# A change to a kernel

A Trainium2 kernel in Tile. Each change is traced through the code before it is run; then its result is given, and at the end why.

## The inputs

From the reference program:

~~~python
D_MODEL = 2048
BATCH = 1
SEQ = 512
DEPTH = 1
PLE_DIM = 256
A_HEADS = 16
A_KV_GROUPS = 4
A_REP = A_HEADS // A_KV_GROUPS
HEAD_DIM = 64
A_WIDTH = A_HEADS * HEAD_DIM
A_KV_WIDTH = A_KV_GROUPS * HEAD_DIM
CMP_LEN = 32
CMP_STRIDE = 16
CMP_RATIO = CMP_LEN // CMP_STRIDE
SEL_BLOCK = 64
SEL_TOP_N = 16
WINDOW = 512
Q_BLOCK = 128
FORCE_BONUS = 1000.0
B_WIDTH = D_MODEL // 2
B_GROUPS = 8
B_GROUP_DIM = B_WIDTH // B_GROUPS
B_CHUNK = 128
N_BRANCHES = 2
NEG = -1e30
EPS = 1e-6
IN_SPLITS = [A_WIDTH,
             6 * A_KV_WIDTH,
             3 * A_HEADS,
             A_WIDTH,
             2 * B_WIDTH,
             B_WIDTH,
             N_BRANCHES * D_MODEL]
IN_WIDTH = int(sum(IN_SPLITS))
SPLIT_IDX = [int(c) for c in np.cumsum(IN_SPLITS)[:-1]]
kernel_name = "hybrid_nsa_gmlp_gated_block"
_drawn_inputs = setup_inputs
def setup_inputs(seed: int = 0) -> dict:
    key = jax.random.key(seed)
    ks = jax.random.split(key, 24)
    f32 = jnp.float32
    nrm = lambda k, shape, sc: jax.random.normal(k, shape, f32) * sc
    L = DEPTH
    return {
        "x": nrm(ks[0], (BATCH, SEQ, D_MODEL), 1.0),
        "p": nrm(ks[1], (DEPTH, BATCH, SEQ, PLE_DIM), 1.0),
        "norm_g": 1.0 + nrm(ks[2], (L, D_MODEL), 0.05),
        "w_in": nrm(ks[3], (L, D_MODEL, IN_WIDTH), D_MODEL ** -0.5),
        "cmp_pe_k": nrm(ks[4], (L, CMP_LEN, HEAD_DIM), 0.1),
        "cmp_w1_k": nrm(ks[5], (L, CMP_LEN, HEAD_DIM, HEAD_DIM), (CMP_LEN * HEAD_DIM) ** -0.5),
        "cmp_w2_k": nrm(ks[6], (L, HEAD_DIM, HEAD_DIM), HEAD_DIM ** -0.5),
        "cmp_pe_v": nrm(ks[7], (L, CMP_LEN, HEAD_DIM), 0.1),
        "cmp_w1_v": nrm(ks[8], (L, CMP_LEN, HEAD_DIM, HEAD_DIM), (CMP_LEN * HEAD_DIM) ** -0.5),
        "cmp_w2_v": nrm(ks[9], (L, HEAD_DIM, HEAD_DIM), HEAD_DIM ** -0.5),
        "ln_v_g": 1.0 + nrm(ks[10], (L, B_WIDTH), 0.05),
        "ln_v_b": nrm(ks[11], (L, B_WIDTH), 0.02),
        "sgu_w": nrm(ks[12], (L, B_GROUPS, B_CHUNK, B_CHUNK), B_CHUNK ** -0.5),
        "sgu_b": 1.0 + nrm(ks[13], (L, B_GROUPS, B_CHUNK), 0.05),
        "w_up_a": nrm(ks[14], (L, A_WIDTH, D_MODEL), A_WIDTH ** -0.5),
        "w_up_b": nrm(ks[15], (L, B_WIDTH, D_MODEL), B_WIDTH ** -0.5),
        "w_out": nrm(ks[16], (L, D_MODEL, D_MODEL), D_MODEL ** -0.5),
        "w_ple": nrm(ks[17], (L, PLE_DIM, D_MODEL), PLE_DIM ** -0.5),
        "w_ple_gate": nrm(ks[18], (L, D_MODEL, D_MODEL), D_MODEL ** -0.5),
        "final_g": 1.0 + nrm(ks[19], (D_MODEL,), 0.05),
    }
def setup_inputs(seed=0):
    import zlib
    import numpy as np
    out = dict(_drawn_inputs(seed))
    spreads = {}
    factors = {'norm_g': 2.693,
     'cmp_pe_k': 8.0,
     'cmp_w1_k': 4.451,
     'cmp_w2_k': 4.421,
     'cmp_pe_v': 21.044,
     'ln_v_g': 8.0,
     'ln_v_b': 33.621,
     'sgu_b': 6.026}
    for name, (base, spread) in spreads.items():
        noise = np.random.default_rng([zlib.crc32(name.encode()), seed]).standard_normal(out[name].shape)
        drawn = base * np.exp(spread * noise) if base else spread * noise
        out[name] = __import__('jax').numpy.asarray(drawn.astype(out[name].dtype))
    for name, factor in factors.items():
        out[name] = (out[name] * factor).astype(out[name].dtype)
    return out
~~~

## The kernel

This version passes the check below. Parts that the changes do not touch are left out, as marked.

~~~python
import math
from collections import deque
from contextlib import ExitStack
from functools import partial
import numpy as np
import concourse.bass as bass
import concourse.tile as tile
from concourse import mybir
from concourse._compat import with_exitstack
from concourse.masks import make_identity
F32 = mybir.dt.float32
F32R = mybir.dt.float32r
# ... lines 13 to 17 left out
P = 128
S = 512
D = 2048
TT = S // P
KT = D // P
HEADS = 16
GROUPS = 4
HD = 64
NCMP = 32
EPS = 1e-6
MASKED = -3.0e32
C_Q, C_KV, C_G, C_ZA, C_UV, C_ZB, C_M = 0, 1024, 2560, 2608, 3632, 5680, 6704
SLOPE = [float(v) for v in np.power(
    np.float32(2.0), -8.0 * np.arange(1, HEADS + 1, dtype=np.float32) / HEADS).astype(np.float32)]
class Job:
    def __init__(self, name, kind, w, c0, cols, kt, act, evac, banks=None, tail=0, c2=None,
                 pairs=("15", "63", "7", "24"), after=None, made=None, order=None):
        self.name, self.kind, self.w, self.c0, self.cols, self.kt = name, kind, w, c0, cols, kt
        self.pairs, self.after, self.made, self.order = pairs, after, made, order
# ... lines 37 to 48 left out
def products(job):
    return [(p, j) for pair in job.pairs for j in range(job.kt // 4) for p in pair]
# ... lines 51 to 53 left out
def kernel_body(ctx: ExitStack, tc: tile.TileContext, x, p, norm_g, w_in,
# ... lines 55 to 59 left out
    norm_g, w_in, ln_g, ln_b, sgu_w, sgu_b = norm_g[0], w_in[0], ln_g[0], ln_b[0], sgu_w[0], sgu_b[0]
# ... lines 61 to 64 left out
    stream = ctx.enter_context(tc.tile_pool(name="stream", bufs=3))
    acts = ctx.enter_context(tc.tile_pool(name="acts", bufs=1))
    psum = ctx.enter_context(tc.tile_pool(name="psum", bufs=2, space=PSUM))
    def bank(kind, name):
        return psum.tile([P, 512], F32, tag=kind, name=name)
# ... lines 70 to 83 left out
    actp = ctx.enter_context(tc.tile_pool(name="actp", bufs=1, side="right"))
# ... lines 85 to 111 left out
    def high(hi, src, scale=None):
# ... lines 113 to 116 left out
    def low(hi, lo, src, scale=None):
# ... lines 118 to 122 left out
    def split(hi, lo, src, scale=None, later=False):
        high(hi, src, scale)
        if later:
            deferred.append(lambda: low(hi, lo, src, scale))
        else:
            low(hi, lo, src, scale)
    lo_t, hi_t = slice(0, 256), slice(256, 512)
    jobs, subs, loads = [], [], []
    background = deque()
    rings = {"raw": 3, "b11": 4, "b12": 4, "more": 4}
    ring_loads = {tag: [] for tag in rings}
    last_sub, before = [], []
    def add_load(tag, src, n, cols):
        r = ring_loads[tag]
        before.append(r[-rings[tag]] if len(r) >= rings[tag] else None)
        r.append(len(loads))
        loads.append((tag, src, n, cols))
        last_sub.append(None)
        return len(loads) - 1
    def weights(job, k, n, c0):
        if job.order:
            k = job.order[k]
        return job.w[k * P:(k + n) * P, c0:c0 + job.cols].rearrange("(k p) c -> p k c", p=P)
    def add_job(job):
        jobs.append(job)
        if job.kind == "S":
# ... lines 149 to 158 stand in the diff
            for pair in job.pairs:
                for j in range(half // 2):
                    for p in pair:
                        for tag in NEEDS[p]:
                            tag = job.b(p) if tag is None else tag
                            if (tag, j) not in ld:
                                r, c = rows[tag[:3]]
                                ld[tag, j] = add_load(tag if r == 0 else "raw",
# ... lines 167 to 172 left out
        first = 0
# ... lines 174 to 180 left out
    raw, parts = {}, {}
    state = {"loads": 0, "sum": 0, "high": 0, "low": 0, "ahead": 0, "more": 1, "pops": 2, "due": 0}
    def load_to(i):
        while state["loads"] <= min(i, len(loads) - 1):
            tag, src, n, cols = loads[state["loads"]]
            if tag == "raw":
                t = stream.tile([P, n, cols], F32, tag="raw", name="raw")
# ... lines 188 to 201 left out
    quad = {}
    def open_quad(*names):
        for name in names:
            st = quad["x" + name] = ExitStack()
            quad[name] = st.enter_context(tc.tile_pool(name="quad_" + name, bufs=1))
    def close_quad(*names):
        for name in names:
            quad.pop("x" + name).close()
            del quad[name]
    def sum_to(i):
# ... lines 212 to 218 stand in the diff
                       "7": ("b11", "b12", "b11"), "4": ("b12", "b21", "b12")}[p]
            nc.vector.tensor_tensor(out=b[o], in0=b[x], in1=b[y], op=ALU.subtract)
# ... lines 221 to 227 stand in the diff
    def split_to(i, more=1):
        while state["high"] < len(subs):
            h = state["high"]
            job, k, n, ld = subs[h]
            if h > (i if job.kind == "S" else i + more):
                break
            sum_to(h)
            if job.kind == "S":
# ... lines 236 to 245 left out
        while state["low"] <= min(i, len(subs) - 1):
            job, k, n, ld = subs[state["low"]]
# ... lines 248 to 264 left out
    def gemm():
        si = 0
        for job in jobs:
            if job.kind == "S":
                sets = {}
                quad["spare"] = "g"
                half = job.kt // 2
# ... lines 272 to 380 left out
        def f(ps):
            st = [stream.tile([P, S], F32R, tag=tag, name="kw" + tag, bufs=n) for tag, n in (("hi", 4), ("lo", 3))]
            split(*st, ps)
            store_keys(st, 1, a)
        return f
    mix = {}
    def mtile(tag, shape, dtype, name):
        return mix["pool"].tile(shape, dtype, tag=tag, name=name, bufs=2 if tag == "v" else 1)
    def evac_vw(ps):
        w = {}
        def part(t):
            def f():
                o = (quad["pool"].tile([P, GROUPS, 2 * HD], F32R, tag="hs", name="vw", bufs=3) if t > 1 else
                     mtile("v", [P, GROUPS, 2 * HD], F32R, "vw"))
                if t == 2:
                    w["g"] = mtile("g1", [P, TT, 48], F32, "gates")
                split(o[:, :, 0:HD], o[:, :, HD:], ps[t][:, :256].rearrange("p (g d) -> p g d", g=GROUPS), later=True)
                nc.scalar.activation(w["g"][:, t], ps[t][:, 256:304], AF.Tanh, scale=0.5)
                deferred.append(lambda: nc.gpsimd.dma_start(v_dram[:, 1, t], o))
            return f
# ... lines 401 to 411 stand in the diff
                h = 2 * ft + hh
                sc = 0.125 / SLOPE[h]
                if ft == 0:
                    q = quad["pool"].tile([P, S], F32R, tag="hs", name="q", bufs=3) if hh else mtile("g0", [P, S], F32R, "q")
                elif ft == 1:
                    q = stream.tile([P, S], F32R, tag="hi", name="q", bufs=4)
                else:
                    q = new_q(h)
# ... lines 420 to 454 left out
    dram = ctx.enter_context(tc.tile_pool(name="dram", bufs=1, space=bass.MemoryType.DRAM))
    spill = dram.tile([S, D], F32, name="spill")
    ob_dram = dram.tile([P, 2, 8, S], F32R, name="ob_d")
    s3_dram = dram.tile([P, 2, 8, 256], F32R, name="s3_d")
    x12_dram = dram.tile([P, 2, 8, 256], F32R, name="x12_d")
# ... lines 460 to 472 stand in the diff
        def f(ps):
            o = pl_in["out"][:, cg]
            for t in ((0, 1, 2, 3), (2, 3, 0, 1))[cg % 4 == 2]:
                if "dddd dddd aaaa adad".split()[cg][t] == "a":
                    nc.scalar.copy(o[:, t], ps[t])
                else:
                    nc.vector.tensor_copy(o[:, t], ps[t])
# ... lines 480 to 482 left out
    for cg in range(4):
        job = Job(f"pl{cg}", "N", w_ple, 512 * cg, 512, 2, lambda k: (pl_in["h"][:, k], pl_in["l"][:, k]),
                  evac_ple(cg), (xs, ys)[cg % 2])
# ... lines 486 to 498 left out
    def block(t, c):
        return slice(t * P, t * P + P), slice(c, c + 512)
    def later(f):
        deferred.append(lambda: deferred.append(f))
    def part_act(p, k, t):
# ... lines 504 to 507 left out
        if p == "7":
# ... lines 509 to 515 stand in the diff
                tag, pool, bufs = {"1": ("s1", quad["pool"], 2), "5": ("hi", stream, 4), "6": ("lo", stream, 3)}[p]
                keep[p] = [pool.tile([P, 512], F32, tag=tag, name="keep" + p, bufs=bufs) for _ in range(2)]
                for t in range(2):
                    nc.scalar.copy(keep[p][t], ps[t])
            elif p in "372":
                other, row, c = {"3": ("6", 0, 512), "7": ("5", 2, 512), "2": ("1", 0, 0)}[p]
                for t in range(2):
                    o = place(row + t, c) if place else keep[other][t]
                    if minus and c:
# ... lines 525 to 527 left out
                        nc.vector.tensor_tensor(out=o, in0=ps[t], in1=keep[other][t], op=ALU.add)
                    later(lambda o=o, t=t: final(row + t, c, o, o))
# ... lines 530 to 536 stand in the diff
    def final_vn(t, c, o, src):
        nc.scalar.activation(o, src, AF.Gelu_apprx_tanh)
        def rest():
            nc.vector.bn_stats(bst[:, t, c // 512], o)
            nc.gpsimd.dma_start(vn_dram[block(t, c)], o)
        later(rest)
    def final_zb(t, c, o, src):
        g = mix["pool"].tile([P, 512], F32, tag="v", name="g", bufs=2)
        nc.scalar.activation(g, src, AF.Tanh, scale=0.5)
# ... lines 546 to 550 left out
    def block_job(n, w, c, evac, kt=KT, act=part_act, **kw):
        add_job(Job(n, "S", w, c, 512, kt, act, evac, tuple(turns[0]), **kw))
        turns.rotate(-1)
# ... lines 554 to 561 left out
    for n, c, final in (("u", C_UV, final_u), ("vn", C_UV + 1024, final_vn), ("zb", C_ZB, final_zb)):
# ... lines 563 to 571 left out
        return (oa_slot[p][:, i, k, t * P:t * P + P] for i in range(2))
    gate_dram = [dram.tile([S, D], F32, name=f"gate{n}") for n in range(2)]
# ... lines 574 to 580 stand in the diff
            for q in range(2):
                for i, a in enumerate((act_h, act_l)):
                    nc.gpsimd.dma_start(a(slice(4 * q, 4 * q + 4), hi_t), x12_dram[:, i, 4 * q:4 * q + 4])
        elif j == 3 and p in "56":
            nc.gpsimd.dma_start(*((ob_h, key_dram[0]) if p == "5" else (ob_l, key_dram[1])))
        elif (p, j) == ("2", 0):
            first_places()
        elif (p, j) == ("4", 0):
# ... lines 589 to 605 stand in the diff
    up_tiles = {}
    def nothing():
        pass
# ... lines 609 to 617 stand in the diff
                                       op0=ALU.add, op1=ALU.mult)
    def final_ub(i):
        def f(t, c, o, src):
            cg = i + c // 256
            gated(o, 1, cg, t, src)
            later(lambda: nc.gpsimd.dma_start(y_dram[block(t, 512 * cg)], o))
        return f
    def place_ua(i):
# ... lines 626 to 632 stand in the diff
        def f(t, c, o, src):
            cg = i + c // 256
            gated(o, 0, cg, t, src)
            later(lambda: nc.gpsimd.dma_start(o, y_dram[block(t, 512 * cg)], accum_op=ALU.add))
# ... lines 637 to 653 stand in the diff
        add_job(Job(name, "S", w, 0, 512, 8, act, evac, banks, made=made,
                    after=lambda p, j: after_up.get((name, p, j), nothing)()))
    made = make("ub", w_up_b)
    for i in range(2):
        up_job(f"ub{i}", w_up_b, made(i), ob_act, evac_quad(final_ub(i), minus=True), ("sto", "tos")[i])
    made = make("ua", w_up_a)
    for i in range(2):
        up_job(f"ua{i}", w_up_a, made(i), oa_act, evac_quad(final_ua(i), place_ua(i), minus=True), ("ost", "sto")[i])
# ... lines 662 to 672 left out
    for cg in range(2):
# ... lines 674 to 690 left out
        nc.scalar.activation(o, src, AF.Tanh, scale=0.5)
    def place_sg(t, c):
        cg = 2 if c else 1
        if cg not in sg_tiles:
            sg_tiles[cg] = place("h3" if c else "h2", F32)
# ... lines 696 to 702 left out
    waiting = [lambda: final_weigh(2, TT - 1)]
    def evac_last(ps, t):
# ... lines 705 to 724 left out
        def put(cg):
            c = slice(512 * cg, 512 * cg + 512)
            rows, o = out[t * P:t * P + P, c], x2_tiles[cg][:, t]
# ... lines 728 to 736 left out
        for cg in (0, 1, 2):
# ... lines 738 to 758 left out
    def parts_later(hi, lo, src, then=None):
# ... lines 760 to 763 left out
        def first():
            high(hi, src)
            deferred.append(second)
        deferred.append(first)
    def new_sum():
        return quad["pool"].tile([P, 2, 256], F32, tag="s1", name="sum", bufs=2)
# ... lines 770 to 799 left out
    def s4_chunk(c, new_sum=new_sum):
        k1, k2 = slice(2 * c, 2 * c + 2), slice(2 * c + 8, 2 * c + 10)
        w = {}
        def first():
            o = w["o"] = new_sum()
            sub(o, act_h(k2, lo_t), sum_part("6", k1, lo_t))
            sub(o, o, sum_part("6", k1, hi_t))
# ... lines 807 to 812 left out
    with tc.tile_pool(name="xin", bufs=4, side="right") as xin:
# ... lines 814 to 879 left out
        for cg in range(4):
# ... lines 881 to 894 left out
    def new_s4(q, dtype=F32R):
        t = s4p.tile([P, 4, S], dtype, tag=f"s4{q}", name=f"s4{q}")
        return t
    open_quad("pool", "b12", "b11")
    ph_mix = ExitStack()
    mix["pool"] = ph_mix.enter_context(tc.tile_pool(name="mix", bufs=1))
# ... lines 901 to 918 left out
    def sgu_items():
        w = {}
        def load():
            w["bn"] = quad["pool"].tile([8, P], F32, tag="s1", name="bn", bufs=2)
# ... lines 923 to 926 left out
            t = w["tri"] = mtile("w", [P, P], F32, "tri")
# ... lines 928 to 933 stand in the diff
            deferred.append(lambda: nc.vector.tensor_copy(sgu_bt, b[:, :8]))
        def mask(hf):
            def f():
                b = bank("g", "ps_w")
                for j in range(4):
                    nc.tensor.transpose(b[:, j * P:j * P + P], w["wn"][hf][:, j], ident)
                def store():
                    o = mtile(f"g{hf}", [P, 4, P], F32, "ws")
                    nc.vector.tensor_tensor(out=o, in0=b.rearrange("p (g t) -> p g t", g=4),
                                            in1=w["tri"].unsqueeze(1).to_broadcast([P, 4, P]), op=ALU.mult)
                    nc.gpsimd.dma_start(ws_dram[:, 4 * hf:4 * hf + 4], o)
                deferred.append(store)
# ... lines 946 to 950 left out
            def f():
                t[n, c] = mtile("v", [P, 8, HD], F32, "w1r")
                src = (w1_k, w1_v)[n].rearrange("l d e -> (l d) e").rearrange("(m p) e -> p m e", p=P)
                nc.gpsimd.dma_start(t[n, c], src[:, 8 * c:8 * c + 8])
            return f
        def parts(n, c):
            def f():
                st = [mtile(f"g{i}", [P, 8, HD], F32R, "w1p") for i in range(2)]
                def store():
                    for i, o in enumerate(st):
                        nc.gpsimd.dma_start(w1_dram[:, :, i, c, n], o)
                parts_later(*st, t[n, c], store)
# ... lines 963 to 971 left out
            def f():
                c = 512 + P * i if i < 4 else P * (i - 4)
                t[i] = mtile("v", [P, TT, P], F32, "kv")
                if i >= 4:
                    nc.gpsimd.dma_start(t[i], kv_dram[:, c:c + P].rearrange("(t p) c -> p t c", p=P))
                    return
                for h in range(2):
                    for r in range(2):
                        nc.gpsimd.dma_start(t[i][:, 2 * h + r].rearrange("p (e d) -> p e d", e=2), kv_dram[
                            256 * h:256 * h + 256, c + HD * r:c + HD * r + HD].rearrange("(p e) d -> p e d", e=2))
# ... lines 982 to 1000 left out
            def f():
                t["v", a] = mtile("v", [P, 2, 256], F32, "vs")
                nc.gpsimd.dma_start(t["v", a], kv_dram[256 * a:256 * a + 256, 256:512].rearrange("(t p) c -> p t c", p=P))
            return f
        def values_parts(i):
            def f():
                o = mtile(f"g{i % 2}", [P, GROUPS, 2 * HD], F32R, "vsp")
                split(o[:, :, 0:HD], o[:, :, HD:], t["v", i // 2][:, i % 2].rearrange("p (g d) -> p g d", g=GROUPS), later=True)
                deferred.append(lambda: nc.gpsimd.dma_start(v_dram[:, 0, i], o))
# ... lines 1010 to 1034 left out
    def chain_items():
# ... lines 1036 to 1042 left out
            def f():
                if o == 0:
                    t["hid"] = [bank("g", f"ps_hid{i}")[:, :260] for i in range(2)]
                th, tl, w = t.pop(o)
                for c in range(2):
                    b = t["hid"][c]
                    nc.tensor.matmul(b, w[:, 0, c], th, start=o == 0, stop=False)
                    nc.tensor.matmul(b, w[:, 0, c], tl, start=False, stop=False)
                    nc.tensor.matmul(b, w[:, 1, c], th, start=False, stop=o == 7)
                if o < 7:
                    load(o + 1)
            return f
        def first():
            t["h0"] = mtile("g0", [P, 260], F32, "h0")
            nc.scalar.copy(t["h0"], t["hid"][0])
            t["w2"] = mtile("g1", [P, 2, HD], F32, "w2")
            for n, w2 in enumerate((w2_k, w2_v)):
                for i in range(2):
                    nc.gpsimd.dma_start(t["w2"][64 * n:64 * n + 64, i], w2)
# ... lines 1062 to 1068 left out
        def third():
            nc.scalar.activation(t["y"][:, 1], t["y"][:, 0], AF.Tanh, scale=0.5)
# ... lines 1071 to 1077 left out
        def fifth():
            h, w2, (lo_r, up_r) = t["h"], t["w2"], halves
            b = t["kc"] = bank("g", "ps_kc")
            nc.tensor.matmul(b[:, :128], w2[lo_r].rearrange("e i f -> e (i f)"), h[lo_r, :, 0], start=True, stop=True)
            b = t["vc"] = bank("g", "ps_vc")
            for g in range(GROUPS):
                nc.tensor.matmul(b[:, g * HD:g * HD + HD], h[up_r, g].rearrange("e r n -> e (r n)"), w2[up_r, 0],
                                 start=True, stop=True)
        def sixth():
            o = mtile("g0", [P, 2, GROUPS, NCMP], F32R, "kcp")
# ... lines 1088 to 1095 stand in the diff
        return items + [first, nothing, second, third, nothing, fourth, nothing, fifth, nothing, sixth]
    pe_items, kv_items = conv_items()
    background.extend(sgu_items() + w1_items() + pe_items)
    state["pops"] = 1
    finish("kv")
    background.extend(kv_items)
    finish("u")
    background.extend(chain_items())
# ... lines 1104 to 1112 left out
    held = {}
    def group(g):
        w = {}
        cols = slice(g * P, g * P + P)
        def grab(name, src, tag, bufs):
            w[name] = mix["pool"].tile([P, TT, P], F32, tag=tag, name="mix_" + name, bufs=bufs)
            nc.gpsimd.dma_start(w[name], src[:, cols].rearrange("(t p) c -> p t c", p=P))
        def first():
# ... lines 1121 to 1128 stand in the diff
            v = w["v"]
            for t in range(TT):
                nc.scalar.activation(v[:, t], v[:, t], AF.Identity, bias=shift[:, t:t + 1], scale=sd[:, t:t + 1])
            def affine():
                for i, op in enumerate((ALU.mult, ALU.add)):
                    nc.vector.tensor_tensor(out=v, in0=v, in1=w["ln"][:, i].unsqueeze(1).to_broadcast([P, TT, P]), op=op)
# ... lines 1135 to 1137 left out
        def spatial():
            if g < 4:
                held["a"] = bank(quad["spare"], "ps_sv")
# ... lines 1141 to 1143 left out
            def gate():
                u, z = (w[n].rearrange("p t c -> p (t c)") for n in "uz")
# ... lines 1146 to 1151 stand in the diff
            b = held["ab"[g < 4]]
# ... lines 1153 to 1163 stand in the diff
        w = {}
        def sums():
            f2, o = (mix["pool"].tile([P, S], F32, tag=tag, name="sob") for tag in ("g1", "g0"))
# ... lines 1167 to 1177 left out
        def part(pq):
            def f():
                o = w["o"][pq]
                h = mix["pool"].tile([P, S], F32R, tag="v", name="sobh", bufs=2)
                high(h, o)
# ... lines 1183 to 1190 stand in the diff
    items = []
    for g in range(4):
        items += group(g) + [nothing] + group(g + 4) + halves_sums(g)
    background.extend(items)
    state["pops"] = 1.16
    def first_places():
# ... lines 1197 to 1218 stand in the diff
        nc.gpsimd.affine_select(out=b0, in_=b0, pattern=[[-1, S]], compare_op=ALU.is_ge, fill=MASKED,
                                base=384, channel_multiplier=1)
        nc.gpsimd.iota(c0, pattern=[[-P, TT], [16, NCMP]], base=31, channel_multiplier=-1,
                       allow_small_or_imprecise_dtypes=True)
        nc.gpsimd.affine_select(out=c0, in_=c0, pattern=[[P, TT], [-16, NCMP]], compare_op=ALU.is_ge, fill=MASKED,
                                base=-31, channel_multiplier=1)
        nc.gpsimd.memset(cm, 1.0)
        nc.gpsimd.affine_select(out=cm, in_=cm, pattern=[[-16, NCMP]], compare_op=ALU.is_ge, fill=0.0,
# ... lines 1227 to 1248 stand in the diff
    prob, obank, oc_t, pct_t = {}, {}, {}, {}
    def scores(s):
# ... lines 1251 to 1254 left out
        st = att.tile([P, 2, 2, 2], F32, tag="st", name="st", bufs=6)
# ... lines 1256 to 1315 left out
    def values(s, bi):
# ... lines 1317 to 1323 left out
        for e, (j, k) in enumerate(bl[bi]):
            w = vt[:, br[j], k, g]
            first = br[j] == 0 and bi == 0 and e == 0
# ... lines 1327 to 1331 left out
    def fold(ft, hf):
# ... lines 1333 to 1340 left out
        def add():
# ... lines 1342 to 1344 left out
            if gated:
# ... lines 1346 to 1353 stand in the diff
            flush()
        b = bank("s", "ps_c")
        for r in range(4):
            for j in range(2):
                nc.tensor.matmul(b, kcp[:, j, 96 - 32 * r:224 - 32 * r], qs[4 * g + r],
                                 start=r == 0 and j == 0, stop=r == 3 and j == 1)
        t = att.tile([P, S], F32, tag="ct", name="ct")
# ... lines 1361 to 1398 left out
    def cmp_values(ft):
        b = bank("s", "ps_c")
        nc.tensor.matmul(b, vcb[:, ft % 2], pct_t["p"], start=True, stop=True)
        t = att.tile([P, S], F32, tag="oc", name="oc")
        nc.scalar.copy(t, b)
        oc_t[ft] = t
    def load_ob(g):
        k = slice(2 * g, 2 * g + 2)
# ... lines 1407 to 1413 stand in the diff
        o, src = made_adds[i]
# ... lines 1415 to 1420 stand in the diff
        f(0)
    n = len(slots)
    credit, per_period = 0.0, (phase_b_units - 27 - 11) / (n + 3)
    for s in range(n + 3):
        events = []
# ... lines 1426 to 1433 left out
        if s < n:
            if ft % 2 == 1 and ft < 7 and j == 3:
                events.append((cmp_keys, (ft + 1) // 2))
            if ft % 2 == 1 and ft < 7 and j == 5:
                events.append((cmp_scores, (ft + 1) // 2))
            if ft % 2 == 0 and ft > 0 and j in (1, 2, 4):
                events.append(({1: cmp_softmax, 2: cmp_weigh, 4: cmp_transpose}[j], ft // 2))
            if j == (3 if ft % 2 else 5):
# ... lines 1442 to 1449 stand in the diff
            if e[0] not in off_pe:
# ... lines 1451 to 1457 left out
    ph_ab.close()
    ph_pre.close()
    open_quad("pool", "more")
    tmp_pool.update(p=quad["pool"], tag="s1", n=2)
    xp = ctx.enter_context(tc.tile_pool(name="xp", bufs=1, side="right"))
    def new_x(dtype=F32):
        t = xp.tile([P, 4, S], dtype, tag="x", name="x")
# ... lines 1465 to 1483 stand in the diff
        w = {}
        def put(src, q, scale=0.5):
            split(oa_slot[q][:, 0, c], oa_slot[q][:, 1, c], src, scale, later=True)
        def sums(i, x, y, op):
            nc.vector.tensor_tensor(out=w["t"][:, i], in0=x, in1=y, op=op)
        def sums_56():
            t = w["t"] = quad["more"].tile([P, 4, 256], F32, tag="oas", name="oas", bufs=2)
# ... lines 1491 to 1497 left out
            def f():
                put(w["t"][:, i], a)
                put(w["t"][:, i + 1], b, scale)
# ... lines 1501 to 1511 left out
    def turn_items(cg, banks):
        def turn(j):
            def f():
                if j == 0:
                    for i in "hl":
                        new_part(i, cg)
                pair = [bank(banks[i], "ps_m") for i in range(2)]
                for i, b in enumerate(pair):
                    for t in range(TT):
                        c = (j + i) * P
                        nc.tensor.transpose(b[:, t * P:t * P + P], a_tiles[cg][:, t, c:c + P], ident)
                for i, b in enumerate(pair):
                    k = 4 * cg + j + i
                    split(act_h(k), act_l(k), b, 0.5, later=True)
            return f
        return [turn(0), nothing, turn(2), nothing]
# ... lines 1528 to 1535 stand in the diff
    background.extend(lambda c=c: oa_rest(c) for c in range(4))
# ... lines 1537 to 1548 stand in the diff
    while background:
        fill(1)
    sums_of["3"] = [new_s4(q) for q in range(2)]
    for c in range(4):
        background.extend(sum_chunk(c))
# ... lines 1554 to 1561 left out
    def turn_x2(cg, banks, dest, n, third=None):
        for j in (0, 2):
            pair = [bank(banks[i], "ps_x2") for i in range(2)]
# ... lines 1565 to 1574 left out
        def f(k, pair):
            o, hi, lo = places()
            for i, b in enumerate(pair):
                nc.scalar.copy(o[:, i], b[:, hi_t])
            def store():
                for i, t in enumerate((hi, lo)):
                    nc.gpsimd.dma_start(s3x_dram[:, i, k], t)
            def subtract():
                for i, b in enumerate(pair):
                    sub(o[:, i], b[:, lo_t], o[:, i])
                parts_later(hi, lo, o, store)
            deferred.append(subtract)
# ... lines 1587 to 1592 left out
        return [stream.tile([P, 2, 256], dt, tag=tag, name="third", bufs=n)
                for dt, tag, n in ((F32, "lo", 3), (F32R, "hi", 4), (F32R, "lo", 3))]
# ... lines 1595 to 1678 left out
    background.extend(lambda t=t: final_add(0, t) for t in range(TT))
# ... lines 1680 to 1693 left out
        nc.gpsimd.dma_start(fg, bass.AP(tensor=final_g.tensor, offset=final_g.offset, ap=[[0, P], [1, D]]))
    def load_tiles():
        x2_tiles[3] = place("h2", F32)
        for t in range(TT):
            nc.gpsimd.dma_start(x2_tiles[3][:, t], x2_dram[block(t, 1536)])
    background.extend(lambda t=t: final_add(2, t) for t in range(TT))
    background.extend([nothing, load_last])
    background.extend(lambda t=t: final_add(1, t) for t in range(TT))
    background.extend([nothing, nothing, load_tiles])
    background.extend(lambda cg=cg: final_weigh(cg, TT - 1) for cg in range(2))
# ... lines 1704 to 1723 left out
~~~

## The check

Each version is built for the chip and then run in the instruction-level simulator with its race detector on. The run must end, and the outputs must be finite and agree with the reference within bounds. A version can fail by a data race, a semaphore race, a deadlock, NaN or inf, wrong values, a read of memory that it has not written, or a refusal by the build. The simulator fills memory that was never written with NaN and refuses most reads of bytes that still belong to an earlier tile. Tile gives a tile its slot at its first write; tiles of one tag take their slots in the order in which the code first writes them, while other ready work may be reordered; a deadlock over slots is found when the kernel is built. The race detector takes semaphore waits and drains, with what follows from them, as order. Queue order serves between TensorE's matmuls and transposes, except in the row-tile case below; on another engine it does not order a compute instruction's write after an earlier compute instruction's read, whatever the distance. It also counts as data races, when nothing orders them, two engines on one PSUM bank and 32-partition quadrant, reads included; two matmuls from different row tiles of one tiling mode into one bank and quadrant; and two Pool instructions in which different Q7 cores both read or both write the same 16 partitions, the cores being counted from each operand's start partition. A wait on an engine's compute instruction covers its earlier compute instructions. Most reads of SBUF or PSUM bytes last written under another tensor's name are refused, padding included.

## Change 1, to the kernel above

~~~diff
--- before.py
+++ after.py
@@ -149,10 +149,14 @@
             half, c2 = job.kt // 2, job.c2
             ld = {}
             if job.made:
-                for i, (p, j) in enumerate(products(job)):
-                    src = job.made(p, j).rearrange("(k p) c -> p k c", p=P)
-                    ld[p, j] = add_load("more" if i % 2 else "raw", src, 2, job.cols)
-                    last_sub[ld[p, j]] = len(subs)
+                for pair, names in zip(job.pairs, (("11", "t"), ("22",), ("7",), ("21",))):
+                    for j in range(half // 2):
+                        for n in names:
+                            src = job.made(n, j).rearrange("(k p) c -> p k c", p=P)
+                            ld[n, j] = add_load("more" if n in "t7" else "raw", src, 2, job.cols)
+                for p, j in products(job):
+                    for n in {"3": ("22",), "4": ("21", "t"), "1": ("11",), "7": ("7",)}.get(p, ()):
+                        last_sub[ld[n, j]] = len(subs)
                     subs.append((job, p, j, ld))
                 return
             rows = {"b11": (0, job.c0), "b12": (0, c2), "b22": (half, c2), "b21": (half, job.c0)}
@@ -212,7 +216,12 @@
         while state["sum"] <= min(i, len(subs) - 1):
             job, p, j, ld = subs[state["sum"]]
             state["sum"] += 1
-            if job.kind != "S" or job.made or p not in "5674":
+            if job.kind != "S" or p not in "5674":
+                continue
+            if job.made:
+                if p in "64":
+                    t = raw[ld["t", j]]
+                    nc.vector.tensor_tensor(out=t, in0=t, in1=raw[ld["22" if p == "6" else "21", j]], op=ALU.add)
                 continue
             b = {tag[:3]: raw[ld[tag, j]] for tag in ("b11", "b12") + (p in "64") * (job.b(p),)}
             o, x, y = {"5": ("b12", "b12", "b11"), "6": ("b12", "b22", "b12"),
@@ -221,7 +230,7 @@
     def source(i):
         job, k, n, ld = subs[i]
         if job.made:
-            return raw[ld[k, n]]
+            return raw[ld[{"1": "11", "3": "22", "7": "7", "2": "21"}.get(k, "t"), n]]
         if job.kind == "S":
             return raw[ld[{"1": "b11", "5": "b12", "6": "b12", "7": "b11", "4": "b12"}.get(k) or job.b(k), n]]
         return raw[ld[0]][:, k - ld[1]:k - ld[1] + n]
@@ -401,11 +410,11 @@
         def last():
             g = w["g"]
             nc.vector.tensor_scalar(out=g, in0=g, scalar1=1.0, scalar2=0.5, op0=ALU.add, op1=ALU.mult)
-            nc.gpsimd.dma_start(gates_dram, g)
+            nc.gpsimd.dma_start(kvg_dram[:, 512:704], g.rearrange("p t c -> p (t c)"))
         background.extend([part(t) for t in (2, 3, 0, 1)] + [last])
     qs, pre = {}, {}
     def new_q(h):
-        return pre["q"].tile([P, S], F32R, tag=f"qs{h % 6}", name=f"qs{h}")
+        return pre["qs"][:, h % 6]
     def evac_q(ft):
         def f(ps):
             for hh in range(2):
@@ -460,13 +469,15 @@
     kv_dram = dram.tile([S, 1024], F32, name="kv_d")
     key_dram = [dram.tile([P, 8, S], F32R, name=f"key{i}_d") for i in range(2)]
     v_dram = dram.tile([P, 2, TT, GROUPS, 2 * HD], F32R, name="v_d")
-    gates_dram = dram.tile([P, TT, 48], F32, name="gates_d")
+    kvg_dram = dram.tile([P, 704], F32, name="kvg_d")
+    def places_of(t):
+        return (t[:, 0:256].rearrange("p (i g n) -> p i g n", i=2, g=GROUPS), t[:, 256:512].rearrange("p (g d) -> p g d", g=GROUPS),
+                t[:, 512:704].rearrange("p (t c) -> p t c", t=TT))
     q_dram = dram.tile([P, 4, S], F32R, name="q_d")
     w1_dram = dram.tile([P, 8, 2, 2, 2, HD], F32R, name="w1_d")
     tok_dram = dram.tile([P, 8, 2, 260], F32R, name="tok_d")
-    kc_dram = dram.tile([P, 2, GROUPS, NCMP], F32R, name="kc_d")
-    vc_dram = dram.tile([P, GROUPS * HD], F32, name="vc_d")
-    sob_dram = {p: dram.tile([P, 2, 4, 256], F32R, name=f"sob{p}_d") for p in "5637"}
+    sob_dram = {pq: dram.tile([P, 2, 2, 4, 256], F32R, name=f"sob{pq}_d") for pq in ("56", "37")}
+    ln_dram = dram.tile([P, 2, 1024], F32, name="ln_d")
     y_dram = dram.tile([S, D], F32, name="y_d")
     ws_dram = dram.tile([P, 8, P], F32, name="ws_d")
     def evac_ple(cg):
@@ -509,7 +520,7 @@
             sl = slice(t * P + 256, t * P + 256 + P)
             return act_h(k, sl), act_l(k, sl)
         return sum_part(p, k, sl), sum_part(p, k, slice(t * P + 256, t * P + 256 + P))
-    def evac_quad(final, place=None, tiles=True, minus=False):
+    def evac_quad(final, place=None, tiles=True, minus=False, c21=None):
         keep = {}
         def e(p, ps):
             if p in "156":
@@ -530,7 +541,9 @@
             else:
                 for t in range(2):
                     o = place(2 + t, 0) if place else None
-                    if tiles and not place:
+                    if c21:
+                        o = c21(t)
+                    elif tiles and not place:
                         o = stream.tile([P, 512], F32, tag="hi", name="c21", bufs=4)
                     final(2 + t, 0, o, ps[t])
         return e
@@ -574,7 +587,7 @@
     def final_gate(n, c0):
         def f(t, c, o, src):
             nc.scalar.activation(o, src, AF.Tanh, scale=0.5)
-            nc.gpsimd.dma_start(gate_dram[n][block(t, c0 + c)], o)
+            nc.scalar.dma_start(gate_dram[n][block(t, c0 + c)], o)
         return f
     def after_last(p, j):
         if j == 3 and p == "7":
@@ -589,17 +602,11 @@
             masks()
         elif (p, j) == ("4", 2):
             last_places()
-    granule = []
-    def after_m(q):
-        def f(p, j):
-            granule.append(0)
-            if len(granule) % 7 == 4:
-                nc.scalar.dma_start(*made_copies[len(granule) // 7])
-            if q == 3:
-                after_last(p, j)
-        return f
+    def last_c21(t):
+        return pre["c21"][:, t]
     for q, (c, n) in enumerate(((0, 0), (0, 1), (1024, 0), (1024, 1))):
-        block_job(f"m{q}", w_in, C_M + D * n + c, evac_quad(final_gate(n, c)), after=after_m(q))
+        block_job(f"m{q}", w_in, C_M + D * n + c, evac_quad(final_gate(n, c), c21=last_c21 if q == 3 else None),
+                  after=after_last if q == 3 else None)
     for s in "z0 q2 q3 z1 q4 q5 z2 q6 q7 z3 z4 z5 z6 z7".split():
         (q_job if s[0] == "q" else z_job)(int(s[1]))
     phase_b_units = 16 * 14
@@ -609,9 +616,10 @@
     def place(tag, dtype):
         return actp.tile([P, 4, S], dtype, tag=tag, name="p_" + tag)
     gate_tiles = {}
-    def load_gate(n, cg, t):
+    def load_gate(n, cg, t, rows=(0, 4)):
         gate_tiles[n, cg] = t
-        nc.gpsimd.dma_start(t, gate_dram[n][:, 512 * cg:512 * cg + 512].rearrange("(t p) c -> p t c", p=P))
+        a, b = rows
+        nc.gpsimd.dma_start(t[:, a:b], gate_dram[n][P * a:P * b, 512 * cg:512 * cg + 512].rearrange("(t p) c -> p t c", p=P))
     a_tiles = {}
     def gated(o, n, cg, t, src):
         nc.vector.scalar_tensor_tensor(out=o, in0=gate_tiles[n, cg][:, t], scalar=1.0, in1=src,
@@ -626,7 +634,7 @@
         def f(t, c):
             cg = i + c // 256
             if cg not in a_tiles:
-                a_tiles[cg] = new_x() if cg == 2 else new_s4(cg % 3, F32)
+                a_tiles[cg] = new_x() if cg > 1 else new_s4(cg, F32)
             return a_tiles[cg][:, t]
         return f
     def final_ua(i):
@@ -637,17 +645,17 @@
         return f
     made_copies, made_adds = [], []
     def make(name, w):
-        m = {(p, j): dram.tile([256, 1024], F32, name=f"{name}{p}{j}_d") for p in "5674" for j in range(2)}
+        m = {(n, j): dram.tile([256, 1024], F32, name=f"{name}{n}{j}_d") for n in "t7" for j in range(2)}
         def part(i, j):
-            r, c = {11: (0, 0), 12: (0, 1024), 21: (512, 0), 22: (512, 1024)}[i]
+            r, c = {"11": (0, 0), "12": (0, 1024), "21": (512, 0), "22": (512, 1024)}[i]
             return w[r + 256 * j:r + 256 * j + 256, c:c + 1024]
-        for p, i, q in (("5", 11, 12), ("6", 22, "5"), ("7", 22, 12), ("4", 21, "6")):
+        for n, i in (("t", "11"), ("7", "22")):
             for j in range(2):
-                made_copies.append((m[p, j], part(i, j)))
-                made_adds.append((m[p, j], part(q, j) if q == 12 else m[q, j]))
+                made_copies.append((m[n, j], part(i, j)))
+                made_adds.append((m[n, j], part("12", j)))
         def src(i):
             c = slice(512 * i, 512 * i + 512)
-            return lambda p, j: (m[p, j] if p in "5674" else part({"1": 11, "3": 22, "2": 21}[p], j))[:, c]
+            return lambda n, j: (m[n, j] if n in "t7" else part(n, j))[:, c]
         return src
     after_up = {}
     def up_job(name, w, made, act, evac, banks):
@@ -928,6 +936,8 @@
             nc.gpsimd.memset(t, 1.0)
             nc.gpsimd.affine_select(out=t, in_=t, pattern=[[1, P]], compare_op=ALU.is_ge, fill=0.0,
                                     base=0, channel_multiplier=-1)
+            for i, src in enumerate((ln_g, ln_b)):
+                nc.gpsimd.dma_start(ln_dram[:, i], bass.AP(tensor=src.tensor, offset=src.offset, ap=[[0, P], [1, 1024]]))
         def bias():
             b = bank("g", "ps_b")
             nc.tensor.transpose(b[:, :8], w["bn"], ident[:8, :8])
@@ -1088,8 +1098,8 @@
             v = mtile("g1", [P, GROUPS * HD], F32, "vcp")
             split(o[:, 0], o[:, 1], t["kc"][:, :128].rearrange("p (g n) -> p g n", g=GROUPS))
             nc.vector.tensor_copy(v, t["vc"][:, :256])
-            nc.gpsimd.dma_start(kc_dram, o)
-            nc.gpsimd.dma_start(vc_dram, v)
+            nc.gpsimd.dma_start(kvg_dram[:, 0:256], o.rearrange("p i g n -> p (i g n)").bitcast(F32))
+            nc.gpsimd.dma_start(kvg_dram[:, 256:512], v)
         items = [lambda: load(0), nothing, nothing]
         for o in range(8):
             items += [step(o), nothing, nothing]
@@ -1121,8 +1131,7 @@
             grab("v", vn_dram, "v", 2)
             grab("u", u_dram, "g0", 1)
             w["ln"] = mix["pool"].tile([P, 2, P], F32, tag="g1", name="ln")
-            for i, src in enumerate((ln_g, ln_b)):
-                nc.gpsimd.dma_start(w["ln"][:, i], bass.AP(tensor=src.tensor, offset=src.offset + P * g, ap=[[0, P], [1, P]]))
+            nc.gpsimd.dma_start(w["ln"], ln_dram[:, :, cols])
             w["w"] = mix["pool"].tile([P, P], F32, tag="w", name="mix_w")
             nc.gpsimd.dma_start(w["w"], ws_dram[:, g])
         def norm():
@@ -1146,6 +1155,7 @@
                 nc.vector.scalar_tensor_tensor(out=u, in0=b, scalar=sgu_bt[:, g:g + 1], in1=u, op0=ALU.add, op1=ALU.mult)
                 nc.vector.tensor_tensor(out=u, in0=u, in1=z, op=ALU.mult)
             deferred.append(gate)
+            nc.scalar.dma_start(*made_copies[2 * (g % 4) + g // 4])
         def turn():
             if g < 4:
                 held["b"] = bank(quad["spare"], "ps_ob")
@@ -1153,11 +1163,15 @@
             for t in range(TT):
                 nc.tensor.transpose(b[:, t * P:t * P + P], w["u"][:, t], ident)
             def store():
-                n = 256 if g < 4 else S
-                h, l = (mix["pool"].tile([P, n], F32R, tag="v", name="ob" + n_, bufs=2) for n_ in "hl")
-                split(h, l, b[:, :n], 0.5)
+                if g < 4:
+                    o = mix["pool"].tile([P, 2, 256], F32R, tag="v", name="ob", bufs=2)
+                    split(o[:, 0], o[:, 1], b[:, :256], 0.5)
+                    nc.gpsimd.dma_start(ob_dram[:, :, g, :256], o)
+                    return
+                h, l = (mix["pool"].tile([P, S], F32R, tag="v", name="ob" + n_, bufs=2) for n_ in "hl")
+                split(h, l, b, 0.5)
                 for i, o in enumerate((h, l)):
-                    nc.gpsimd.dma_start(ob_dram[:, i, g, :n], o)
+                    nc.gpsimd.dma_start(ob_dram[:, i, g], o)
             deferred.append(store)
         return [first, nothing, nothing, norm, nothing, second, nothing, spatial, nothing, nothing, turn]
     def halves_sums(g):
@@ -1183,8 +1197,7 @@
                 def second():
                     nc.vector.tensor_tensor(out=o.bitcast(F32R), in0=o, in1=h.bitcast(F32), op=ALU.subtract)
                     for i, t in enumerate((h, o.bitcast(F32R))):
-                        for n, p in enumerate(pq):
-                            nc.gpsimd.dma_start(sob_dram[p][:, i, g], t[:, 256 * n:256 * n + 256])
+                        nc.gpsimd.dma_start(sob_dram[pq][:, :, i, g], t.rearrange("p (n s) -> p n s", n=2))
                 deferred.append(second)
             return f
         return [nothing, sums, nothing, part("56"), part("37"), nothing]
@@ -1197,22 +1210,20 @@
         assert not background
         ph_mix.close()
         close_quad("b11")
-        pool = pre["q"] = ph_pre.enter_context(tc.tile_pool(name="pre", bufs=1, side="right"))
-        for h in range(4):
-            qs[h] = new_q(h)
-            nc.gpsimd.dma_start(qs[h], q_dram[:, h])
-        kc_h = pre["kc_h"] = pool.tile([P, GROUPS, NCMP], F32R, name="kc_h")
-        kc_l = pre["kc_l"] = pool.tile([P, GROUPS, NCMP], F32R, name="kc_l")
-        vc = pre["vc"] = pool.tile([P, GROUPS, HD], F32, name="vc")
-        gates = pre["gates"] = pool.tile([P, TT, 48], F32, name="gates")
-        for o, i in ((kc_h, kc_dram[:, 0]), (kc_l, kc_dram[:, 1]), (vc.rearrange("p g d -> p (g d)"), vc_dram),
-                     (gates, gates_dram)):
-            nc.gpsimd.dma_start(o, i)
+        pool = ph_pre.enter_context(tc.tile_pool(name="pre", bufs=1, side="right"))
+        pre["qs"] = pool.tile([P, 6, S], F32R, name="qs")
+        qs.update((h, new_q(h)) for h in range(4))
+        nc.gpsimd.dma_start(pre["qs"][:, 0:4], q_dram)
+        kvg = pool.tile([P, 704], F32, name="kvg")
+        nc.gpsimd.dma_start(kvg, kvg_dram)
+        pre["kc"], pre["vc"], pre["gates"] = places_of(kvg)
+        pre["vcb"] = pool.tile([P, 2, P], F32, name="vcb")
         kcp = pre["kcp"] = pool.tile([P, 2, 224], F32R, name="kcp")
         b0 = pre["b0"] = pool.tile([P, S], F32, name="b0")
         c0 = pre["c0"] = pool.tile([P, TT, NCMP], F32, name="c0")
         cm = pre["cm"] = pool.tile([P, NCMP], F32, name="cm")
         nc.gpsimd.memset(kcp.bitcast(F32), 0.0)
+        nc.gpsimd.memset(pre["vcb"], 0.0)
     def masks():
         b0, c0, cm = pre["b0"], pre["c0"], pre["cm"]
         nc.gpsimd.iota(b0, pattern=[[1, S]], base=-384, channel_multiplier=-1, allow_small_or_imprecise_dtypes=True)
@@ -1227,22 +1238,21 @@
                                 base=-31, channel_multiplier=1)
     def last_places():
         close_quad("b12")
-        pool = ph_pre.enter_context(tc.tile_pool(name="pre_v", bufs=1, side="right"))
-        pre["vt"] = pool.tile([P, 2, TT, GROUPS, 2 * HD], F32R, name="vt")
-        nc.gpsimd.dma_start(pre["vt"], v_dram)
-    ph_pre = ExitStack()
+        pool = ph_c21.enter_context(tc.tile_pool(name="pre_c", bufs=1, side="right"))
+        pre["c21"] = pool.tile([P, 2, S], F32, name="c21")
+    ph_pre, ph_c21 = ExitStack(), ExitStack()
     finish("m3")
     for _ in range(4):
         flush()
     close_quad("pool")
     o32 = [new_s4(q, F32) for q in range(2)]
-    vt, kc_h, kc_l, vc, gates, kcp, b0, c0, cm = (pre[n] for n in "vt kc_h kc_l vc gates kcp b0 c0 cm".split())
+    ph_c21.close()
+    vt = ph_pre.enter_context(tc.tile_pool(name="pre_v", bufs=1, side="right")).tile([P, 2, TT, GROUPS, 2 * HD], F32R, name="vt")
+    kc, vc, gates, kcp, vcb, b0, c0, cm = (pre[n] for n in "kc vc gates kcp vcb b0 c0 cm".split())
     fill(8)
     ph_b = ph_ab.enter_context(ExitStack())
     att = ph_b.enter_context(tc.tile_pool(name="att", bufs=1))
     tmp_pool.update(p=att, tag="zt", n=1)
-    vcb = att.tile([P, 2, P], F32, name="vcb")
-    nc.gpsimd.memset(vcb, 0.0)
     slots = []
     for ft in range(8):
         slots += [(ft, 3, (0,)), (ft, 3, (1,)), (ft, 2, (0,)), (ft, 2, (1,)), (ft, 1, (0, 1)), (ft, 0, (0, 1))]
@@ -1346,8 +1356,8 @@
                 nc.gpsimd.tensor_tensor(out=dst, in0=dst, in1=tf, op=ALU.mult)
         deferred.append(add)
     def cmp_keys(g):
-        for j, t in ((0, kc_h), (1, kc_l)):
-            nc.gpsimd.tensor_copy(kcp[:, j, 96:128], t[:, g].bitcast(F32))
+        for j in range(2):
+            nc.gpsimd.tensor_copy(kcp[:, j, 96:128], kc[:, j, g])
     def cmp_scores(g):
         for ft in (2 * g, 2 * g + 1):
             finish(f"q{ft}")
@@ -1407,7 +1417,7 @@
         for i, o in enumerate((ob_h, ob_l)):
             if g < 2:
                 nc.gpsimd.dma_start(o[:, k, lo_t], ob_dram[:, i, k, lo_t])
-                nc.gpsimd.dma_start(o[:, k, hi_t], sob_dram["5"][:, i, k])
+                nc.gpsimd.dma_start(o[:, k, hi_t], sob_dram["56"][:, 0, i, k])
             else:
                 nc.gpsimd.dma_start(o[:, k], ob_dram[:, i, k])
     def add_half(i):
@@ -1415,6 +1425,7 @@
         nc.gpsimd.dma_start(o, src, accum_op=ALU.add, max_dma_last_dim=4096)
     off_pe = (cmp_keys, cmp_weigh, weigh, load_ob, add_half)
     cmp_keys(0)
+    nc.gpsimd.dma_start(vt, v_dram)
     for f, u in zip((cmp_scores, cmp_softmax, cmp_weigh, cmp_transpose), (4, 3, 4, 8)):
         fill(u)
         flush()
@@ -1442,8 +1453,8 @@
                 events.append((cmp_values, ft))
             if ft % 2 == 1 and j == 5:
                 events.append((load_ob, ft // 2))
-            if s % 3 == 1:
-                events.append((add_half, s // 3))
+            if s % 6 == 1:
+                events.append((add_half, s // 6))
         events += tq[1:] + vq[1:]
         share = per_period / sum(e[0] not in off_pe for e in events)
         for e in events:
@@ -1465,19 +1476,28 @@
         return t
     def load_ob_sum(p, t):
         t = ob_slot[p] = t.rearrange("p a s -> p (a s)").rearrange("p (i k s) -> p i k s", i=2, k=4)
-        nc.gpsimd.dma_start(t, sob_dram[p])
+        nc.gpsimd.dma_start(t, sob_dram["56" if p in "56" else "37"][:, p in "67"])
     load_ob_sum("3", new_x(F32R))
     finish("za7")
     load_ob_sum("6", place("l3", F32R))
-    load_ob_sum("7", place("l1", F32R))
-    def ub_gates(i):
-        load_gate(1, i + 2, place("h3", F32))
-        load_gate(1, i, quad["more"].tile([P, TT, 512], F32, tag="gates", name="gates_b"))
-    ub_gates(0)
-    after_up["ub1", "5", 0] = lambda: ub_gates(1)
+    def gate_pieces(i, hooks):
+        def third(rows):
+            if not rows[0]:
+                gate_places["a"] = place("h3", F32)
+            load_gate(1, i + 2, gate_places["a"], rows)
+        def first(rows):
+            if not rows[0]:
+                gate_places["b"] = quad["more"].tile([P, TT, 512], F32, tag="gates", name="gates_b")
+            load_gate(1, i, gate_places["b"], rows)
+        for hook, f, rows in zip(hooks, (third, third, first, first), ((0, 2), (2, 4)) * 2):
+            after_up[hook] = partial(f, rows)
+    gate_places = {}
+    gate_pieces(0, [("ub0", *h) for h in (("5", 1), ("6", 0), ("3", 0), ("3", 1))])
+    gate_pieces(1, (("ub0", "2", 1), ("ub1", "1", 0), ("ub1", "1", 1), ("ub1", "6", 0)))
+    after_up["ub0", "5", 0] = lambda: load_ob_sum("7", place("l1", F32R))
     def new_slot(p, tag):
         oa_slot[p] = actp.tile([P, 2, 4, 256], F32R, tag=tag, name="oa" + p)
-    for p, tag in zip("15637", ("h0", "l0", "h2", "l2", "h1")):
+    for p, tag in zip("15637", ("h2", "l2", "h0", "l0", "h1")):
         new_slot(p, tag)
     def oa_chunk(c):
         f1, f2 = o_row(c), o_row(c + 4)
@@ -1528,8 +1548,7 @@
     gate_places = [o[:, 4 * n:4 * n + 4].bitcast(F32) for o in (ob_h, ob_l) for n in range(2)]
     for _ in range(3):
         flush()
-    for cg, t in zip((2, 0), gate_places):
-        load_gate(0, cg, t)
+    load_gate(0, 2, gate_places[0])
     new_slot("2", "l1")
     new_slot("4", "h3")
     state["pops"] = 1
@@ -1537,12 +1556,10 @@
     def other_rings():
         close_quad("more")
         open_quad("b12", "b11")
-    def later_gates():
-        for cg, t in zip((3, 1), gate_places[2:]):
-            load_gate(0, cg, t)
-    after_up["ua0", "7", 0] = later_gates
-    after_up["ua1", "5", 1] = lambda: background.extend(turn_items(0, "gg"))
-    after_up["ua1", "3", 1] = lambda: background.extend(turn_items(2, "gg"))
+    for hook, cg, t in ((("5", 1), 0, 1), (("7", 0), 3, 2), (("2", 1), 1, 3)):
+        after_up["ua0", *hook] = partial(load_gate, 0, cg, gate_places[t])
+    after_up["ua1", "5", 1] = lambda: background.extend(turn_items(2, "gg"))
+    after_up["ua1", "3", 1] = lambda: background.extend(turn_items(0, "gg"))
     after_up["ua1", "4", 0] = other_rings
     finish("ua1")
     background.extend(5 * [nothing] + turn_items(3, "gs") + [nothing] + turn_items(1, "gs"))
~~~

### Trace

1. Hunks in order.
- `add_job`: ten loads per made job instead of fourteen, with tags `raw` and `more` and new `last_sub` entries.
- `sum_to`, `source`: `t` is updated in place in SBUF.
- `last`, `places_of`, `kvg_dram`: three DRAM spills merge into one [P, 704] tile.
- `new_q`: one [P, 6, S] tile.
- `sob_dram`, `ln_dram`: regrouped.
- `evac_quad`, `last_c21`: a new output tile for m3.
- `final_gate`: its DMA moves to the scalar queue. `after_m` goes, and the copies move into `spatial`.
- `load_gate` gains `rows`. `a_tiles[3]` moves from tag s40 to x.
- `make`: four DRAM tiles per weight.
- `store` for g<4: one v tile.
- `first_places`, `last_places`: pools pre, pre_c, pre_v. vcb moves to pre, and the vt load is later.
- `add_half`: every sixth slot.
- `gate_pieces`, oa tags, turn order and the ua0 hooks change.

2. Algebra of the made weights. Before: 5 = 11+12, 6 = 22+5, 7 = 22+12, 4 = 21+6. Now DRAM holds t = 11+12 and 7 = 22+12. In `sum_to`, "6" adds `raw[22]` to t, giving 11+12+22, and "4" adds `raw[21]`, giving all four. Same values.

3. Does an in-place add reach t before an earlier reader? Products with kt 8 run 1,0 5,0 1,1 5,1 6,0 3,0 6,1 3,1 7,0 7,1 2,0 4,0 2,1 4,1 (indices 0 to 13). t0 is split at 1, added at 4, added at 11. t1 is split at 3, added at 6, added at 13. For kind S the high part stops at i, and the low part runs to i, so the low part of index 3 precedes the add at 6. The add is traced before the split by `sum_to(h)`. The orders are real dependencies on one tile, which the framework tracks. Closed.

4. Ring reuse. raw (3 slots) sees 11_0, 11_1, 22_0, 22_1, 21_0, 21_1. more (4 slots) sees t0, t1, 7_0, 7_1. `last_sub`: 11 at 0 and 2, 22 at 5 and 7 (after the adds of 6 at 4 and 6), 7 at 8 and 9, 21 and t at 11 and 13. In the next job t0 waits for 11, t1 for 13, and 22_0 for 21_1, at 13. They are needed at 15, 17 and 18. 21_0 follows 11_1 of its own job, at 2. No load waits for a later use of itself. The body of `load_to` is partly left out, but the first two loads keep the tags raw, more, as before, so the point at which `more` must be open is unchanged.

5. `other_rings` closes `more` after ("ua1","4",0). Is t1 still to be read at index 13? The old index 13 was odd, hence also in `more`, with the same split time. The only new access is the add, traced before that split's high part. The timing matches; gemm's lines are left out.

6. Copies and adds. `made_copies` has 4 entries for ub and 4 for ua. The index `2 * (g % 4) + g // 4` gives for g = 0, 4, 1, 5, 2, 6, 3, 7 the values 0 to 7, each once. Adds: s = 1, 7, ..., 43 gives i = 0 to 7, with n = 48. All copies are issued before `first_places`, whose assert requires an empty background, so each add follows its copy in the code. The Trainium skill's DMA page warns that an accumulate needs the earlier DMA's semaphore; this is the same DRAM tile, so a tracked dependency supplies it.

7. kvg. Columns 0:256 are kc (2*4*32), 256:512 vc, 512:704 gates (4*48 = 192). All three are written in background items before `first_places` reads them. `bitcast(F32)` keeps the DMA free of a cast, and `kc[:, j, g]` is [P, 32], matching `kcp[:, j, 96:128]`. `vcb` is zeroed in `first_places`, before its use.

8. qs. `q_dram` [P, 4, S] fills slots 0:4. Heads 4 and up write `pre["qs"][:, h % 6]` from ft 2 on, after m3. Could q6 overwrite q0 unread? Rotation was h % 6 before too, and the reads and the write now hit overlapping bytes of one tile, so they are ordered as traced, which keeps q0 only if its last read is traced before the write of q6.

9. sob and ln. The write `[:, :, i, g]` is [P, 2, 256] from `(n s)`. The read `[:, p in "67"]` gives n = 1 for 6 and 7 and n = 0 for 3; a Python bool is an int, so it indexes. "5" reads n = 0. ln: two broadcast DRAM copies precede `ln_dram[:, :, cols]`, shape [P, 2, P]. Sources may repeat.

10. The v tag, bufs 2. For g<4 one tile replaces two. `w["v"]` ends its reads in `spatial`, before `store`, so no third tile is first written ahead of the last use of the first. No cycle.

11. c21. `last_places` runs after ("4", 2). The "4" evacuation follows j = 3, so the tile exists, and `final_gate` writes then reads it. `ph_c21.close()` comes after `finish("m3")`; pre_v opens above pre in LIFO order. Space: pre_c is 4 KiB where pre_v was 16 KiB, and vcb adds 1 KiB, so what m3 takes after `last_places` falls. The vt load sits after `cmp_keys(0)` and before the slot loop calls `values`.

12. ub gates. "3" finalises rows 0,1 of cg i+2, "7" rows 2,3 of it, "2" rows 0,1 of cg i, "4" rows 2,3 of it. ub0 hooks: (5,1), (6,0), (3,0), (3,1), each ahead. For ub1 the new h3 is first written after ("ub0","2",1), index 12. The old h3 is last read by the final of "7", evacuated after 9 and two flushes on: three products. The gates tile is rewritten after ("ub1","1",1), three products after index 13. The earlier code replaced both after two products, at ("ub1","5",0), so the margin is wider. The name `gate_places` is later rebound to a list; the ub hooks need the dict. The rebinding hands out ob_h and ob_l, which ub1 still reads, so ub1 has to be finished there; that `finish` line is left out.

13. oa slots and turns. 1,5 use h2,l2 and 6,3 use h0,l0. `turn_items(2)` after ("ua1","5",1) needs h2,l2 free, and `turn_items(0)` after ("3",1) needs h0,l0: matched. a_tiles[3] now shares tag x with a_tiles[2]; its first write is the evacuation of "3", and turn 2 is queued from index 3, exactly as turn 0 was for s40. ob sum "7" is loaded after ("ub0","5",0), before index 8, and l1 is retaken only after ub.

14. ua gates: cg 2 at once, cg 0 at (5,1), cg 3 at (7,0), cg 1 at (2,1), in four distinct places and all before use. `after_up["ua0", *hook]` is valid syntax on Python 3.11 and later, a small residual risk.

15. Nothing printed fails. The riskiest new access is the in-place add on `t`, closed by `sum_to(h)` together with `"4": ("21", "t")` in `last_sub`. Next are the h3 reuse and the left-out gemm timing. The forecast is a pass.

Verdict before the run: it passes the check (chance of passing: 80 in 100).

### Result

The version passed the check. It also gave the right result on a Trainium2 chip.

## Why change 1 passed

A near version deadlocked:

~~~text
DeadlockException: Deadlock detected!
Tile act_h2_10692 (needed by I-10704, InstActivation from kernel.py::116) is waiting for a slot of tag 'h2' of pool 'actp' (bufs=1); all of that tag's slots are held by oa6_9637.
Tile raw_10724 (needed by I-10725, InstDMACopy from kernel.py::194) is waiting for a slot of tag 'raw' (without tag= or offset=, a tile's tag is its name) of pool 'stream' (bufs=3); all of that tag's slots are held by raw_10558, raw_10606, raw_10670.
Tile ps_m_10742 (needed by I-10744, InstMatmult from kernel.py::1540) is waiting for a slot of tag 'g' of pool 'psum' (bufs=2); all of that tag's slots are held by ps_m_10694, ps_m_10695.
[cut]
~~~

From that version to this one:

~~~diff
--- before.py
+++ after.py
@@ -604,5 +604,5 @@
             last_places()
     def last_c21(t):
-        return pre["vt"][:, 0, t].rearrange("p g c -> p (g c)").bitcast(F32)
+        return pre["c21"][:, t]
     for q, (c, n) in enumerate(((0, 0), (0, 1), (1024, 0), (1024, 1))):
         block_job(f"m{q}", w_in, C_M + D * n + c, evac_quad(final_gate(n, c), c21=last_c21 if q == 3 else None),
@@ -1239,7 +1239,7 @@
     def last_places():
         close_quad("b12")
-        pool = ph_pre.enter_context(tc.tile_pool(name="pre_v", bufs=1, side="right"))
-        pre["vt"] = pool.tile([P, 2, TT, GROUPS, 2 * HD], F32R, name="vt")
-    ph_pre = ExitStack()
+        pool = ph_c21.enter_context(tc.tile_pool(name="pre_c", bufs=1, side="right"))
+        pre["c21"] = pool.tile([P, 2, S], F32, name="c21")
+    ph_pre, ph_c21 = ExitStack(), ExitStack()
     finish("m3")
     for _ in range(4):
@@ -1247,5 +1247,7 @@
     close_quad("pool")
     o32 = [new_s4(q, F32) for q in range(2)]
-    vt, kc, vc, gates, kcp, vcb, b0, c0, cm = (pre[n] for n in "vt kc vc gates kcp vcb b0 c0 cm".split())
+    ph_c21.close()
+    vt = ph_pre.enter_context(tc.tile_pool(name="pre_v", bufs=1, side="right")).tile([P, 2, TT, GROUPS, 2 * HD], F32R, name="vt")
+    kc, vc, gates, kcp, vcb, b0, c0, cm = (pre[n] for n in "kc vc gates kcp vcb b0 c0 cm".split())
     fill(8)
     ph_b = ph_ab.enter_context(ExitStack())
@@ -1496,5 +1498,5 @@
     def new_slot(p, tag):
         oa_slot[p] = actp.tile([P, 2, 4, 256], F32R, tag=tag, name="oa" + p)
-    for p, tag in zip("15637", ("h0", "l0", "h2", "l2", "h1")):
+    for p, tag in zip("15637", ("h2", "l2", "h0", "l0", "h1")):
         new_slot(p, tag)
     def oa_chunk(c):
~~~

The place most likely to break is the turn order for `ua1`. `turn_items(2, "gg")` is now queued after `("ua1", "5", 1)`, product 3, and its `new_part` and `split` need new tiles in h2 and l2. The line `for p, tag in zip("15637", ("h2", "l2", "h0", "l0", "h1"))` puts products 1 and 5 there; their last uses are products 2 and 3, so both slots can be released. Products 6 and 3 sit in h0 and l0, wanted only by `turn_items(0, "gg")`, queued after product 7.

The near version kept `("h0", "l0", "h2", "l2", "h1")`, so h2 held oa6, still wanted at products 4 and 6. The message says this: `act_h2_10692` waits for tag h2, held by `oa6_9637`. The two `ps_m` tiles keep both g banks and a `raw` load waits too. Likely I-10744, a transpose in TensorE's queue that waits for a g bank, stands before the matmuls that read oa6 last; the message is cut and does not show that link. Tile's rule decides: a slot passes on only when its old tile's uses are done, and a cycle of such waits is refused while building. The kernel before the change turned cg 0 first, matching h0 and l0.

The trace in hindsight. The forecast was right. Step 13 decided it: it pairs h2, l2 with products 1, 5 and h0, l0 with products 6, 3, which is exactly what the near version lacks.

Step 12 is false in "The earlier code replaced both after two products" and "so the margin is wider". Old h3 is last read by the final of "7", after product 9, and was replaced at product 15, six products on; now it is three, so that margin shrinks. Only the gates tile goes from two to three.

Step 5 (`gemm` timing), step 10 (the end of the v reads) and step 12 (the `finish` before `gate_places` is rebound) rested on left-out lines. The pass settles these for the simulator, and the syntax doubt of step 14.

To carry over. When a change reorders the steps that refill single-buffer tags, list for each tag which tile holds it and the last product that reads that tile, and check that the refill is queued after that product.
